# A change to a kernel

A Trainium2 kernel in raw Bass. Each change is traced through the code before it is run; then its result is given, and at the end why.

## The inputs

From the reference program:

~~~python
D_MODEL = 1024
BATCH = 1
SEQ = 512
DEPTH = 1
GRID_W = 64
CTX_LEN = 256
HEAD_DIM = 64
ATTN_Q_HEADS = 8
ATTN_KV_HEADS = 2
ATTN_GROUP = ATTN_Q_HEADS // ATTN_KV_HEADS
WINDOW = 128
ATTN_BLOCK = 128
ROPE_BASE = 10000.0
DN_HEADS = 8
DN_HEAD_DIM = 64
CONV_W = 3
CHUNK = 64
N_DIR = 2
D_FF = 4 * D_MODEL
EPS = 1e-6
NEG_INF = -1e30
ATTN_WIDTH = ATTN_Q_HEADS * HEAD_DIM
KV_WIDTH = ATTN_KV_HEADS * HEAD_DIM
DN_WIDTH = DN_HEADS * DN_HEAD_DIM
IN_SPLITS = (ATTN_WIDTH, KV_WIDTH, KV_WIDTH, DN_WIDTH, DN_WIDTH, DN_WIDTH, DN_WIDTH,
             N_DIR * DN_HEADS, N_DIR * DN_HEADS, D_MODEL, D_MODEL)
IN_WIDTH = 4 * DN_WIDTH + ATTN_WIDTH + 2 * KV_WIDTH + 2 * N_DIR * DN_HEADS + 2 * D_MODEL
DEPTH_2 = 2
POOL_WIDTH = 512
POOL_WINDOWS = (2, 4, 8, 16)
POOL_GROUPS = len(POOL_WINDOWS)
POOL_GC = POOL_WIDTH // POOL_GROUPS
N_HEADS = 4
V_DIM = 2 * HEAD_DIM
QK_WIDTH = N_HEADS * 2 * HEAD_DIM
ATTN_WIDTH_2 = N_HEADS * V_DIM
MIX_WIDTH = POOL_WIDTH + ATTN_WIDTH_2
def setup_inputs(seed=0):
    out = dict(first_inputs(seed))
    for name, value in second_inputs(seed + 1).items():
        if name != "x":
            out[name + "_2"] = value
    return out
def setup_inputs(seed=0):
    import zlib
    import numpy as np
    out = dict(_drawn_inputs(seed))
    spreads = {}
    factors = {'ctx': 3.89,
     'g_norm1': 2.672,
     'q_norm_g': 8.0,
     'k_norm_g': 8.0,
     'attn_sink': 8.0,
     'dn_norm_g': 5.29,
     'g_mix_2': 7.854,
     'g_mlp_2': 4.124,
     'lam_q2_2': 5.594,
     'g_subln_2': 22.165}
    for name, (base, spread) in spreads.items():
        noise = np.random.default_rng([zlib.crc32(name.encode()), seed]).standard_normal(out[name].shape)
        drawn = base * np.exp(spread * noise) if base else spread * noise
        out[name] = __import__('jax').numpy.asarray(drawn.astype(out[name].dtype))
    for name, factor in factors.items():
        out[name] = (out[name] * factor).astype(out[name].dtype)
    return out
~~~

## The kernel

This version passes the check below. Parts that the changes do not touch are left out, as marked.

~~~python
# ... lines 1 to 4 stand in the diff
F32 = mybir.dt.float32
F32R = mybir.dt.float32r
BF16 = mybir.dt.bfloat16
ALU = mybir.AluOpType
ACT = mybir.ActivationFunctionType
AXX = mybir.AxisListType.X
P = 128
KT = 8
T = 512
TC = 256
# ... lines 15 to 20 stand in the diff
          ("sel", 32))
CONSTS2 = (("perm2", 128), ("edge", 64))
CW = sum(w for _, w in CONSTS)
CW2 = sum(w for _, w in CONSTS2)
PAR1 = (("c", 16), ("bada", 48), ("gn1", 8), ("gn2", 8), ("qg", 1), ("kg", 1), ("sink", 8), ("convw", 36),
        ("alog", 1), ("dtb", 1), ("dng", 1))
PAR2 = (("c", 16), ("bada", 48), ("gmix", 8), ("gmlp", 8), ("spool", 4), ("gsub", 1), ("lam", 4), ("gfin", 8))
PW1 = sum(w for _, w in PAR1)
PW2 = sum(w for _, w in PAR2)
def offsets(fields):
    at, out = 0, {}
    for n, w in fields:
        out[n] = (at, w)
        at += w
    return out
class Sig:
    def __init__(self, handle):
        self.handle, self.n, self.at, self.counting = handle, 0, {}, True
    def __call__(self, name=None, by=1):
        self.n += by
        self.at[name] = self.n
        return self.handle, by
    def also(self, name):
        self.at[name] = self.n
    def __getitem__(self, name):
        return self.handle, self.at.get(name, 0) if self.counting else self.at[name]
    def prev(self):
        return self.handle, self.n
# ... lines 49 to 51 left out
class Banks:
    def __init__(self, views, by):
        self.views, self.by, self.at = views, by, {}
        self.restart()
    def restart(self):
        self.n, self.tenant, self.use = 0, [None] * 8, range(8)
    def take(self, name, among=None, width=1):
        among = list(among or self.use)
        b = among[self.n % len(among)]
        self.n += 1
        old = {self.tenant[x] for x in range(b, b + width)} - {None}
        for x in range(b, b + width):
            self.tenant[x] = name
        self.at[name] = b
        return [s[o] for o in sorted(old, key=str) for s in self.by if o in s.at]
# ... lines 67 to 69 left out
    def two(self, name):
        return self.views[self.at.get(name, 0) // 2]
def build(nc, I, out):
    ctx = ExitStack()
    with ctx:
        sigs = []
        def sig(name):
            sigs.append(Sig(ctx.enter_context(nc.semaphore(name))))
            return sigs[-1]
        hi, lo = sig("piece_hi"), sig("piece_lo")
        acc = sig("tensor_done")
# ... lines 81 to 85 left out
        def sb(name, shape, dt=F32, stack=ctx):
            return stack.enter_context(nc.sbuf_tensor(name, shape, dt))
        raw = sb("raw", [P, RAWN, 4096])
        ws = sb("ws", [P, WSN, 2, 1024], F32R)
        hh = sb("hh", [P, 2, KT, T], F32R)
# ... lines 91 to 97 left out
        rs = sb("rs", [P, T])
        sq = sb("sq", [P, 2, T])
        mi = sb("mi", [P, 8])
        REST = 18432
# ... lines 102 to 106 left out
        ar, = region([("ar", [P, REST], F32)])
        hc1, = region([("hc1", [P, 2, KT, TC], F32R)])
# ... lines 109 to 111 left out
        _, _, g2, gc2 = region([("pad_a", [P, KT, TC], F32), ("pad_b", [P, 2, KT, TC], F32R),
                                ("g2", [P, 2, KT, T], F32R), ("gc2", [P, 2, KT, TC], F32R)])
        psum = [ctx.enter_context(nc.psum_tensor(f"ps{i}", [P, 1024], F32)) for i in range(4)]
        ps = Banks(psum, (act, dve))
# ... lines 116 to 123 left out
        def Q(name):
            a, w = po[name]
            return par1[:, a:a + w]
# ... lines 127 to 131 left out
        def pair(tile, k, sl=slice(None)):
            return tile[:, 0, k, sl], tile[:, 1, k, sl]
        def of(tile, at=0, sl=slice(None)):
# ... lines 135 to 174 left out
        for i in range(4):
            dense(f"w1{i}", I["w_1"][i])
            if i == 0:
                att = hold("att")
# ... lines 179 to 216 left out
        def w_of(n):
            _, _, _, pk, pc = pieces[n]
            return [ws[:, n % WSN, h, 0:pk * pc].rearrange("p (k c) -> p k c", k=pk) for h in range(2)]
        def sync_loads(e):
            for name, k, src, w, before in loads:
                if before in final:
                    e.wait_ge(*lo[final[before]])
# ... lines 224 to 228 left out
        def split_hi(e, upto):
            while done["hi"] <= min(upto, len(pieces) - 1):
                n = done["hi"]
                done["hi"] += 1
                e.wait_ge(*raw_in[pieces[n][1]][pieces[n][0]])
                if n >= WSN:
                    e.wait_ge(*acc["used", n - WSN])
                e.activation(w_of(n)[0], pieces[n][2], ACT.Copy).then_inc(*hi(n))
        def split_lo(e, upto):
            while done["lo"] <= min(upto, len(pieces) - 1):
                n = done["lo"]
                done["lo"] += 1
                e.wait_ge(*hi[n])
                h, l = w_of(n)
                e.tensor_tensor(l, pieces[n][2], h.bitcast(F32), ALU.subtract).then_inc(*lo(n))
# ... lines 244 to 265 left out
        def table(e, n):
            e.add_instruction(mybir.InstLoadActFuncSet(
                name=nc.get_next_instruction_name(), act_func_set_id=n,
                engine=mybir.EngineType.Activation, ins=[], outs=[]))
# ... lines 270 to 313 left out
        def act_ada(e, i):
# ... lines 315 to 317 left out
            e.activation(ada_row, ps["ada", i], ACT.Copy).then_inc(*act(("ada", i)))
        def dve_ada(e, i):
            _, blk, l = adas[i]
            o = mods[:, l, 4 * blk:4 * blk + 4, :]
            bias = (Q2("bada", l - 1) if l else Q("bada"))[:, 4 * blk:4 * blk + 4]
            e.wait_ge(*acc["adaT", i])
            e.reduce_sum(o, ps["adaT", i].rearrange("p (m g j) -> p m j g", m=4, g=4)[:, :, 0:2, :], AXX).then_inc(
                *dve(("adaT", i)))
            e.wait_ge(*dve.prev())
            e.tensor_tensor(o, o, bias.rearrange("p (m o) -> p m o", o=1).to_broadcast([P, 4, 2]), ALU.add).then_inc(
                *dve(("mod", i)))
        def dve_gain(e, o, m, part_, j, g):
            e.scalar_tensor_tensor(o, m[:, part_ * 8:part_ * 8 + 8, j], 1.0, g, ALU.add, ALU.mult).then_inc(*dve())
        def act_square(e, tag, k, x, bufs):
            if k > 1:
                e.wait_ge(*dve[tag, "sum", k - 1])
            e.activation(bufs[min(k, 1)], x, ACT.Square).then_inc(*act((tag, "sq", k)))
        def dve_square_sum(e, tag, k, bufs):
            e.wait_ge(*act[tag, "sq", k])
            if k > 1:
                e.wait_ge(*dve[tag, "sum", k - 1])
            e.tensor_tensor(bufs[0], bufs[0], bufs[1], ALU.add).then_inc(*dve((tag, "sum", k)))
        def pe_stat(e, tag, n, bufs, among=None):
            for t in ps.take((tag, "st"), among):
                e.wait_ge(*t)
            e.wait_ge(*dve[tag, "sum", KT - 2])
            e.matmul(ps[tag, "st"][:, 0:n], ones[:, :], bufs[0], start=True, stop=False)
            e.wait_ge(*act[tag, "sq", KT - 1])
            e.matmul(ps[tag, "st"][:, 0:n], ones[:, :], bufs[1], start=False, stop=True).then_inc(*acc((tag, "st")))
        def act_root(e, name, o, src, scale):
            e.activation(o, src, ACT.Ln, scale=scale, bias=eps[0:o.shape[0], :]).then_inc(*act(name))
            e.wait_ge(*act.prev())
            e.activation(o, o, ACT.Exp, scale=-0.5).then_inc(*act((name, "root")))
# ... lines 351 to 358 left out
        def act_norm(e, tag, bv, dst, bufs):
            for k in range(KT):
                e.wait_ge(*dve[tag, "y", k])
                e.activation(dst[:, 0, k, :], bufs[k % 4], ACT.Identity, bias=bv(k)).then_inc(*act((tag, "hi", k)))
        def dve_norm(e, tag, x, r, av, bv, dst, bufs, stats=None):
            e.wait_ge(*act[stats or tag, "rs"])
            e.wait_ge(*dve.prev())
            for k in range(KT + 2):
# ... lines 367 to 371 left out
                if k >= 2:
                    e.wait_ge(*act[tag, "hi", k - 2])
                    e.scalar_tensor_tensor(dst[:, 1, k - 2, :], bufs[(k - 2) % 4], bv(k - 2),
                                           dst[:, 0, k - 2, :].bitcast(F32), ALU.add, ALU.subtract).then_inc(
                        *dve((tag, k - 2)))
        def act_head(e, name, dst, src, s, square, waits=()):
# ... lines 378 to 394 left out
        def dve_head_scale(e, name, dst, g, r):
            e.wait_ge(*act[(name, "bd"), "root"])
            e.scalar_tensor_tensor(dst, dst, g, r, ALU.mult, ALU.mult).then_inc(*dve((name, "scaled")))
        def pe_head_turn(e, name, n, dst, perm, ready):
# ... lines 399 to 401 left out
            e.matmul(ps[name, "pm"][:, 0:n], C(perm), dst, start=True, stop=True).then_inc(*acc((name, "pm")))
        def dve_head_turn(e, name, n, dst, tables, r):
            e.wait_ge(*acc[name, "pm"])
            e.wait_ge(*dve.prev())
            e.tensor_tensor(r, ps[name, "pm"][:, 0:n], tables[:, 1, 0:n], ALU.mult).then_inc(*dve((name, "pm")))
            e.tensor_tensor(dst, dst, tables[:, 0, 0:n], ALU.mult).then_inc(*dve())
            e.wait_ge(*dve.prev())
            e.tensor_tensor(dst, dst, r, ALU.add).then_inc(*dve((name, "end")))
        YA = REST - 2048
# ... lines 411 to 415 left out
        kT, kTc = part(4096, 4, T), part(6144, 4, TC)
        qT = part(7168, 4, T)
        vT, vTc = part(9216, 4, T), part(11264, 4, TC)
# ... lines 419 to 421 left out
        ya = qa = part(YA, 4, T)
# ... lines 423 to 478 left out
        convs = [(f"w1{i}", n, m, base + m, t, tc) for i, n, base, t, tc in
# ... lines 480 to 482 left out
        def tensor_qkv(e):
# ... lines 484 to 501 left out
            acc.also(("used", 2))
            for m in range(4):
                pe_tile(e, 3 + m, [(("q", m), of(hh), T, None)])
# ... lines 505 to 507 left out
                    pe_head_sum(e, ("q", m - 1), T, sq[:, 0, :])
            for i in range(2):
                pe_conv(e, i)
                pe_head_turn(e, ("q", 2 + i), T, qa[:, 2 + i, :], "perm1", dve[("q", 2 + i), "scaled"])
                if i == 0:
                    pe_head_sum(e, ("q", 3), T, sq[:, 0, :])
        def pe_conv(e, i):
            _, n, m, j, t, tc = convs[i]
# ... lines 516 to 521 stand in the diff
        def dve_conv(e, n, m, j, k, dst):
            w, src, c = Q("convw"), ps[n, m, k], dst.shape[1]
            e.wait_ge(*act["conv", n, m, k])
            e.scalar_tensor_tensor(dst[:, 1:c], src[:, 0:c - 1], w[:, j:j + 1], dst[:, 1:c], ALU.mult,
                                   ALU.add).then_inc(*dve())
            e.wait_ge(*dve.prev())
            e.scalar_tensor_tensor(dst[:, 0:c - 1], src[:, 1:c], w[:, 24 + j:25 + j], dst[:, 0:c - 1], ALU.mult,
                                   ALU.add).then_inc(*dve((n, m, k)))
        ab_x = [(("ab0"), abr[0:48, 0:T], T), (("ab1"), abr[0:48, T:T + TC], TC)]
        ab_s = [sq[0:48, 0, 0:T], rs[0:48, 0:TC]]
        ea, qg8 = mi[0:32, 1:2], mi[:, 6:7]
        def scalar_qkv(e):
            split_hi(e, 2)
            act_head(e, "k", ka, ps["k"][:, 0:T], sq[:, 0, :], True, [dve["c1", KT - 1]])
            act_head(e, "kc", kac, ps["kc"][:, 0:TC], s_kc, True)
            split_hi(e, 3)
            for name, at, n in (("v", 0, 4), ("vc", 4, 2)):
                e.wait_ge(*acc[name])
                e.activation(va[:, at:at + n, :].rearrange("p t n -> p (t n)"), ps[name][:, 0:n * 128],
                             ACT.Copy).then_inc(*act(name))
            act_head_root(e, "k", T, sq[:, 1, :])
            act_head_root(e, "kc", TC, r_kc)
            e.activation(ea, Q("alog")[0:32, :], ACT.Exp).then_inc(*act("ea"))
            split_hi(e, 4)
            for i, (name, x, n) in enumerate(ab_x):
                e.wait_ge(*acc[name])
                e.activation(x, ps[name][0:48, 0:n], ACT.Identity, bias=Q("dtb")[0:48, :]).then_inc(*act(name))
                if i == 0:
                    e.wait_ge(*acc["k", "bd"])
                e.wait_ge(*act.prev())
                e.activation(ab_s[i], x, ACT.Abs).then_inc(*act())
                e.wait_ge(*act.prev())
                e.activation(ab_s[i], ab_s[i], ACT.Exp, scale=-1.0).then_inc(*act())
                e.wait_ge(*act.prev())
                e.activation(ab_s[i], ab_s[i], ACT.Ln, bias=1.0).then_inc(*act((name, "sp")))
                e.wait_ge(*dve[name, "min"])
                e.activation(x[32:48, :], x[32:48, :], ACT.Exp).then_inc(*act((name, "beta")))
# ... lines 559 to 564 left out
            for i in range(2):
                if i == 1:
                    act_head_root(e, ("q", 3), T, sq[:, 1, :])
                act_conv_tile(e, i)
        def act_conv_tile(e, i):
            _, n, m, j, t, tc = convs[i]
            split_hi(e, min(7 + i + 2, 18))
            act_conv(e, n, m, j, 0, t[:, m, :])
            if tc is not None:
                act_conv(e, n, m, j, 1, tc[:, m, :])
        def vector_qkv(e):
            split_lo(e, 3)
            dve_head_scale(e, "k", ka, Q("kg"), sq[:, 1, :])
            dve_head_scale(e, "kc", kac, Q("kg"), r_kc)
            dve_head_turn(e, "k", T, ka, cs1, rs[:, :])
# ... lines 580 to 586 stand in the diff
                e.wait_ge(*act[name, "sp"])
                e.scalar_tensor_tensor(x[32:48, :], x[32:48, :], 0.0, s[32:48, :], ALU.min, ALU.subtract).then_inc(
                    *dve())
                e.scalar_tensor_tensor(x[0:32, :], x[0:32, :], 0.0, s[0:32, :], ALU.max, ALU.add).then_inc(
                    *dve((name, "min")))
                e.wait_ge(*dve.prev())
                e.tensor_scalar(x[0:32, :], x[0:32, :], ea, None, ALU.mult).then_inc(*dve((name, "g")))
            for m in range(4):
                split_lo(e, 3 + m + 2)
                if m > 0:
                    dve_head_scale(e, ("q", m - 1), qa[:, m - 1, :], qg8, sq[:, 1, :])
                if m > 1:
                    dve_head_turn(e, ("q", m - 2), T, qa[:, m - 2, :], cs1, rs[:, :])
# ... lines 600 to 604 left out
        def dve_conv_tile(e, i):
            _, n, m, j, t, tc = convs[i]
            split_lo(e, min(7 + i + 2, 18))
            dve_conv(e, n, m, j, 0, t[:, m, :])
            if tc is not None:
                dve_conv(e, n, m, j, 1, tc[:, m, :])
        def meet(e, own, stage):
            own.also(("end", stage))
            for s in (acc, act, dve, pool):
                if s is not own or s is not acc:
                    e.wait_ge(*s["end", stage])
        pbuf = [att[:, i * 640:(i + 1) * 640] for i in range(2)]
        ptb = [att[:, 1280 + i * 640:1920 + i * 640].rearrange("p (j q) -> p j q", j=5) for i in range(4)]
        mb = att[:, 3840:4032].bitcast(BF16).rearrange("p (i n) -> p i n", i=3)
        identb, maskb = mb[:, 0, :], mb[:, 1:3, :]
        items = [(qb, t4, p) for qb in range(4) for t4 in range(4) for p in range(2)]
# ... lines 621 to 636 stand in the diff
            return 256 + 128 * len(keys_of(items[i][0]))
        def head_of(i):
            return items[i][1] + 4 * items[i][2]
        def small_of(i):
            return [mvec[:, 24 + (i % 4) * 4 + k:25 + (i % 4) * 4 + k] for k in range(4)]
        def pe_attention_scores(e, i):
            qb, t4, p = items[i]
            sl = halves(p)
            q = qa[sl, t4, qb * 128:qb * 128 + 128]
            for t in ps.take(("a1s", i), (PAIRS[i % 2],), 2):
                e.wait_ge(*t)
            o = ps.two(("a1s", i))
            kbs = keys_of(qb)
            for j, kb in enumerate(kbs):
                oj = o[:, 256 + j * 128:384 + j * 128]
                if kb != qb:
                    e.matmul(oj, identb, maskb[:, 0 if kb < qb else 1, :], start=True, stop=False)
                e.matmul(oj, q, ka[sl, kb * 128:kb * 128 + 128], start=kb == qb, stop=True)
            e.matmul(o[:, 0:256], q, kac[sl, :], start=True, stop=True).then_inc(*acc(("a1s", i)))
        def pe_attention_turn(e, i):
            e.wait_ge(*dve["a1p", i])
            for t in ps.take(("a1t", i), (PAIRS[i % 2],), 2):
                e.wait_ge(*t)
            o = ps.two(("a1t", i))
            for j in range(width_of(i) // 128):
                m = e.transpose(o[:, j * 128:j * 128 + 128], pbuf[i % 2][:, j * 128:j * 128 + 128], C("ident"))
            m.then_inc(*acc(("a1t", i)))
        def pe_attention_out(e, i, half):
            qb, t4, _ = items[i]
            kbs, nt = keys_of(qb), width_of(i) // 128
            if half == 0:
                if t4 == 0:
                    for t in ps.take(("a1o", qb), (4,)):
                        e.wait_ge(*t)
                e.wait_ge(*act["a1t", i])
            for j in (range(2), range(2, nt))[half]:
                for p in range(2):
                    vt = va[:, 4 + j, halves(p)] if j < 2 else va[:, kbs[j - 2], halves(p)]
                    m = e.matmul(ps["a1o", qb][halves(p), t4 * 128:t4 * 128 + 128], vt, ptb[(i - 1 + p) % 4][:, j, :],
                                 start=j == 0, stop=j == nt - 1)
            if half:
# ... lines 678 to 774 stand in the diff
            if s < 4:
# ... lines 776 to 786 stand in the diff
                    for p in range(2):
# ... lines 788 to 823 stand in the diff
        def pe_tokens(e, i):
            src, srcc, _, n2 = turned[i]
            for t in ps.take(("tok", i)):
                e.wait_ge(*t)
            for half in range(2):
                n = 2 * n2 + half
                tl, at = (src, n * 64) if n < 8 else (srcc, (n - 8) * 64)
                for r in range(4):
                    c = (half * 4 + r) * 64
                    for sl in (halves(0), halves(1)):
                        m = e.matmul(ps["tok", i][sl, c:c + 64], tl[sl, r, at:at + 64], C("i64")[sl, :], start=True,
                                     stop=True)
            m.then_inc(*acc(("tok", i)))
# ... lines 837 to 843 stand in the diff
                    a = 4 + i // 2
# ... lines 845 to 851 stand in the diff
                e.matmul(ps["l2", i][:, 0:n], C("bd"), s2[i % 2][:, 0:n], start=True, stop=True).then_inc(
                    *acc(("l2", i)))
                if i % 4 == 3:
                    a = 7 + i // 4
                    pe_ada(e, a)
                    pe_ada_t(e, a - 1)
            pe_ada_t(e, 9)
            meet(e, acc, "unit")
# ... lines 860 to 876 stand in the diff
                act_root(e, ("l2", i), rt[i % 2][:, 0:n], ps["l2", i][:, 0:n], 1.0)
                if i % 4 == 3:
                    act_ada(e, 7 + i // 4)
            meet(e, act, "unit")
            for i in range(6, 12, 2):
# ... lines 882 to 896 stand in the diff
                e.wait_ge(*acc["tok", i])
# ... lines 898 to 909 stand in the diff
            dve_ada(e, 9)
            meet(e, dve, "unit")
            for i in range(7, 12, 2):
                e.wait_ge(*acc["tok", i])
                e.tensor_copy(token_rows(i), ps["tok", i]).then_inc(*dve(("tok", i)))
        X3 = "p (x v) -> p x v"
        sA, sX, sXt, sV, sIT, sE = (ar[:, 9216 + i * 512:9728 + i * 512].rearrange(X3, x=8) for i in range(6))
        sKt, sR, sU, sT2 = (scr[:, i * 512:(i + 1) * 512].rearrange(X3, x=8) for i in range(4))
        oacc = scr[:, 2048:4096].rearrange("p (n r v) -> p n r v", n=8, r=4)
        sVb = sq[:, 1, :].rearrange(X3, x=8)
        sS = ar[:, 3072:3584].rearrange(X3, x=8)
        sD = ar[:, 3584:4096].rearrange(X3, x=8)
# ... lines 922 to 933 left out
        def mine(d):
# ... lines 935 to 960 left out
        def pe_delta(e, s, ph, d):
            A, X, Xt, V, IT, E, Kt, R, U, T2, Vb, S, D = mine(d)
            n, latent = chunk_of(s, d), s >= 4
            kt_, at = (kT, n * 64) if n < 8 else (kTc, (n - 8) * 64)
# ... lines 965 to 1027 left out
        def dve_delta(e, s, ph, d):
# ... lines 1029 to 1031 left out
            if ph == 0:
                e.tensor_tensor(D, i64b, rowb(Gc, s, d), ALU.mult).then_inc(*dve(("D", s, d)))
            elif ph == 1:
                e.wait_ge(*acc["g", s, d])
                e.tensor_tensor(D, rowb(Gc, s, d), head4(("g", s, d)), ALU.subtract).then_inc(*dve(("g", s, d)))
                e.wait_ge(*dve.prev())
                e.tensor_tensor(E, D, both(mst[:, d:d + 1, :]), ALU.add).then_inc(*dve(("E", s, d)))
                if latent:
                    if s > 4:
                        e.wait_ge(*acc["io", s - 1, d])
                    e.tensor_tensor(IT, both(mic[:, d:d + 1, :]), D, ALU.subtract).then_inc(*dve(("ITa", s, d)))
# ... lines 1043 to 1045 left out
                e.wait_ge(*dve.prev())
                e.tensor_tensor(A, A, rowb(bet, s, d), ALU.mult).then_inc(*dve(("A", s, d)))
            elif ph == 2:
# ... lines 1049 to 1054 left out
                e.wait_ge(*dve.prev())
                e.tensor_tensor(Xt, i64b, V, ALU.subtract).then_inc(*dve(("Xt", s, d, 0)))
            elif 3 <= ph < 13:
# ... lines 1058 to 1061 left out
                else:
                    e.wait_ge(*acc["z", s, d, l])
                    e.tensor_tensor(Xt, Xt, head4(("z", s, d, l)), ALU.subtract).then_inc(*dve(("z", s, d, l)))
                    dve.also(("Xt", s, d, l))
                    if l < 5:
                        e.wait_ge(*acc["z2", s, d, l])
                        e.tensor_tensor(X, X, head4(("z2", s, d, l)), ALU.subtract).then_inc(*dve(("z2", s, d, l)))
            elif ph == 13:
                e.wait_ge(*acc["ks", s, d])
                e.tensor_tensor(R, head4(("ks", s, d)), rowb(beG, s, d), ALU.mult).then_inc(*dve(("ks", s, d)))
                e.wait_ge(*dve.prev())
                e.wait_ge(*pool["Vb", s, d])
                e.tensor_tensor(R, Vb, R, ALU.subtract).then_inc(*dve(("R", s, d)))
# ... lines 1075 to 1079 left out
            elif ph == 14:
                e.wait_ge(*acc["u", s, d])
                e.tensor_tensor(S, S, rowb(egl, s, d), ALU.mult).then_inc(*dve(("Sg", s, d)))
            elif ph == 15:
                e.wait_ge(*acc["d", s, d])
                e.wait_ge(*dve["Sg", s, d])
                e.tensor_tensor(S, S, head4(("d", s, d)), ALU.add).then_inc(*dve(("d", s, d)))
                if latent:
                    e.wait_ge(*acc["io", s, d])
                    e.tensor_tensor(T2, T2, head4(("io", s, d)), ALU.add).then_inc(*dve(("io", s, d)))
        def scalar_delta(e):
            meet(e, act, "tokens")
            for i, (s, ph, d) in enumerate(turns):
                A, X, Xt, V, IT, E, Kt, R, U, T2, Vb, S, D = mine(d)
                if ph == 1:
                    e.wait_ge(*dve["E", s, d])
                    e.activation(heads(E), heads(E), ACT.Exp).then_inc(*act(("E", s, d)))
                    if s >= 4:
                        e.wait_ge(*dve["ITa", s, d])
                        e.activation(heads(IT), heads(IT), ACT.Exp).then_inc(*act(("IT", s, d)))
                elif ph == 14:
                    e.wait_ge(*acc["u", s, d])
                    e.activation(heads(U), ps["u", s, d][:, 0:256], ACT.Copy).then_inc(*act(("u", s, d)))
# ... lines 1103 to 1107 left out
        def gpsimd_delta(e):
            meet(e, pool, "tokens")
            before = load_before["scr"]
            e.wait_ge(*(lo[final[before]] if before in final else acc[before]))
            e.memset(sS.rearrange("p x v -> p (x v)"), 0.0).then_inc(*pool("S"))
            for s, ph, d in turns:
                A, X, Xt, V, IT, E, Kt, R, U, T2, Vb, S, D = mine(d)
                n = chunk_of(s, d)
                if ph == 1:
                    if s:
                        e.wait_ge(*acc["d", s - 1, d])
                    e.tensor_tensor(Kt, ktok[:, n, :, :], rowb(tail, s, d), ALU.mult).then_inc(*pool(("Kt", s, d)))
# ... lines 1120 to 1122 left out
                elif ph == 2:
                    e.wait_ge(*dve["A", s, d])
                    e.tensor_tensor(X, A, both(lv[:, 0:1, :]), ALU.mult).then_inc(*pool())
                    e.wait_ge(*pool.prev())
# ... lines 1127 to 1325 left out
        def second(l):
# ... lines 1327 to 1422 left out
            def tensor_in2(e):
# ... lines 1424 to 1432 left out
                for kh in range(4):
# ... lines 1434 to 1436 left out
                    for i in range(6):
# ... lines 1438 to 1440 left out
                        src, at = (hc2, i * 128) if i < 2 else (hh, (i - 2) * 128)
# ... lines 1442 to 1509 left out
            def dve_pool(e, m, j):
                w, win = (T, TC)[j], 2 << m
                ed = C("edge").rearrange("p (g e) -> p g e", g=4)
                two, cur = pool_two(j), pool_up(j)
# ... lines 1514 to 1551 left out
            def scalar_mix(e):
                meet(e, act, (l, "in"))
                for m in range(4):
                    for j in range(1 if last else 2):
                        dst, src = split_mix(m, j)
                        e.activation(dst[:, 0, m, :], src, ACT.Copy).then_inc(*act((l, "mix", m, j)))
            def vector_mix(e):
                meet(e, dve, (l, "in"))
                for m in range(4):
                    for j in range(1 if last else 2):
                        dst, src = split_mix(m, j)
# ... lines 1563 to 1568 left out
            def pe_scores2(e, i):
                kind, qb, t4 = jobs[i]
# ... lines 1571 to 1588 left out
            def pe_out2(e, i):
                kind, qb, t4 = jobs[i]
# ... lines 1591 to 1624 left out
            def act_soft2(e, i):
                n, sm = cols_of(i), small2(i)
                for p in range(2):
# ... lines 1628 to 1632 left out
                    e.activation((e_buf[i % 2], e_second)[p][:, 0:n], ps.two((l, "s2", i, p))[:, 0:n], ACT.Exp,
                                 scale=0.125, bias=sm[:, 2 * p:2 * p + 1],
                                 accum_out=sm[:, 2 * p + 1:2 * p + 2]).then_inc(*act((l, "s2", i, p)))
# ... lines 1636 to 1647 left out
            def norm2_dst(b):
                kind, qb, _ = jobs[4 * b]
                dst = hc2 if kind else hh
# ... lines 1651 to 1677 left out
            def vector_attention2(e):
                for i in range(nj):
                    n, sm = cols_of(i), small2(i)
                    for p in range(2):
                        nm = sm[:, 2 * p:2 * p + 1]
# ... lines 1683 to 1812 left out
        with nc.Block() as block:
            @block.tensor
            def _(e):
                tensor_program(e)
            @block.vector
            def _(e):
                vector_program(e)
            @block.scalar
            def _(e):
                scalar_program(e)
            @block.gpsimd
            def _(e):
                gpsimd_program(e)
            @block.sync
            def _(e):
# ... lines 1828 to 1869 left out
def kernel(**inputs):
# ... lines 1871 to 1873 left out
    def tiles(w, cols=512):
# ... lines 1875 to 1886 left out
    aq, ak, av, dq, dk, dv, dz, da, db, ga, gd = (w[:, a:b] for a, b in zip(cut[:-1], cut[1:]))
# ... lines 1888 to 1900 left out
    def rows(v, at=0):
# ... lines 1902 to 1927 left out
    arrays, I = {}, {}
# ... lines 1929 to 1931 left out
        I[name] = nc.dram_tensor(f"in_{name}", a.shape, F32, kind="ExternalInput").ap()
# ... lines 1933 to 1936 left out
~~~

## The check

Each version is built for the chip and then run in the instruction-level simulator with its race detector on. The run must end, and the outputs must be finite and agree with the reference within bounds. A version can fail by a data race, a semaphore race, a deadlock, NaN or inf, wrong values, a read of memory that it has not written, or a refusal by the build. The simulator fills memory that was never written with NaN and refuses most reads of bytes that still belong to an earlier tile.

## Change 1, to the kernel above

~~~diff
--- before.py
+++ after.py
@@ -1,4 +1,5 @@
 from contextlib import ExitStack
+from itertools import cycle
 import numpy as np
 import concourse.bass as bass
 from concourse import mybir
@@ -15,6 +16,7 @@
 EPS = 1e-6
 SET_EXP_LN = 6
 SET_SIGMOID = 2
+SET_EXP_TANH = 0
 NEG = -1e30
 CONSTS = (("ident", 128), ("bd", 128), ("perm1", 128), ("trif", 128), ("trib", 128),
           ("mprev", 128), ("mnext", 128), ("i64", 64), ("mstrict", 128), ("mincl", 128), ("lvl", 6 * 64),
@@ -516,6 +518,7 @@
             pe_tile(e, 7 + i, streams(n, m, tc is not None))
         def act_conv(e, n, m, j, k, dst):
             w = Q("convw")
+            e.wait_ge(*dve["convw"])
             e.wait_ge(*acc[n, m, k])
             e.activation(dst, ps[n, m, k][:, 0:dst.shape[1]], ACT.Identity, scale=w[:, 12 + j:13 + j]).then_inc(
                 *act(("conv", n, m, k)))
@@ -580,7 +583,8 @@
             e.wait_ge(*act["ea"])
             e.tensor_scalar(ea, ea, -1.0, None, ALU.mult).then_inc(*dve())
             e.tensor_scalar(qg8, Q("qg"), 0.125, None, ALU.mult).then_inc(*dve("qg8"))
-            e.wait_ge(*dve["qg8"])
+            e.tensor_scalar(Q("convw"), Q("convw"), 0.5, None, ALU.mult).then_inc(*dve("convw"))
+            e.wait_ge(*dve["convw"])
             split_lo(e, 4)
             for i, (name, x, n) in enumerate(ab_x):
                 s = ab_s[i]
@@ -621,16 +625,35 @@
         NI = len(items)
         PAIRS = (0, 2, 4)
         nsink = mvec[:, 56:64]
-        def attention_turns():
-            tiles = list(range(2, len(convs)))
-            for k, i in enumerate(range(-1, NI + 3)):
-                yield "step", i
-                if k % 4 == 3 and tiles:
-                    yield "conv", tiles.pop(0)
-                if k == 8:
-                    yield "gates", 0
-            for i in tiles:
-                yield "conv", i
+        flows = [(i, g) for i, c in enumerate(convs) for g in range(1 if c[5] is None else 2)]
+        FIRST = 4
+        sg = [ar[:, 14592 + i * 512:15104 + i * 512] for i in range(2)]
+        def flow(f):
+            i, g = flows[f]
+            _, n, m, j, t, tc = convs[i]
+            return n, m, j, g, (tc if g else t)[:, m, :]
+        def attention_steps():
+            parts = [(f, k) for f in range(FIRST, len(flows)) for k in range(KT)]
+            todo = sum(1 if flows[f][1] else 2 for f, _ in parts)
+            steps, given, spent = [], 0, 0
+            for n in range(NI + 4):
+                mine = []
+                if n >= 1 and n not in (9, 11):
+                    spent += 1
+                while given < len(parts) and \
+                        sum(1 if flows[f][1] else 2 for f, _ in parts[:given]) * 30 < todo * spent:
+                    mine.append(parts[given])
+                    given += 1
+                steps.append(mine)
+            assert given == len(parts)
+            ended = {f: n for n, mine in enumerate(steps) for f, k in mine if k == KT - 1}
+            at = {what: {n: [f for f in ended if ended[f] + late == n] for n in range(NI + 8)}
+                  for what, late in (("conv", 1), ("taps", 2), ("tanh", 3), ("silu", 4))}
+            for f in range(FIRST):
+                at["tanh"][1 + f].append(f)
+                at["silu"][2 + f].append(f)
+            for n in range(NI + 8):
+                yield n - 1, steps[n] if n < len(steps) else [], {what: at[what][n] for what in at}
         def keys_of(qb):
             return list(range(max(0, qb - 1), min(4, qb + 2)))
         def width_of(i):
@@ -678,97 +701,150 @@
                 m.then_inc(*acc(("a1u", i)))
                 if t4 == 3:
                     acc.also(("a1o", qb))
+        def pe_flow_part(e, f, k, banks):
+            i, g = flows[f]
+            n, m, _, _, dst = flow(f)
+            if k == 0:
+                if g == 0:
+                    e.wait_ge(*hi[7 + i])
+                    e.wait_ge(*lo[7 + i])
+                for t in ps.take((n, m, g), (next(banks),)):
+                    e.wait_ge(*t)
+            lh, ll = (w[:, k, :] for w in w_of(7 + i))
+            rh, rl = pair(hc1 if g else hh, k)
+            o = ps[n, m, g][:, 0:TC if g else T]
+            e.matmul(o, lh, rh, start=k == 0, stop=False)
+            e.matmul(o, lh, rl, start=False, stop=False)
+            x = e.matmul(o, ll, rh, start=False, stop=k == KT - 1)
+            if k == KT - 1:
+                x.then_inc(*acc((n, m, g)))
+                if f == len(flows) - 1 or flows[f + 1][0] != i:
+                    acc.also(("used", 7 + i))
         def tensor_attention(e):
-            ps.use = range(5, 8)
+            banks = cycle((5, 6, 7))
             e.wait_ge(*dve["mb"])
             e.wait_ge(*dve[("q", 3), "end"])
-            for what, i in attention_turns():
-                if what == "conv":
-                    pe_conv(e, i)
-                elif what == "gates":
+            for i, parts, _ in attention_steps():
+                if 0 <= i - 1 < NI:
+                    pe_attention_turn(e, i - 1)
+                if 3 <= i < NI + 3:
+                    if i % 2:
+                        pe_attention_out(e, i - 2, 0)
+                    else:
+                        pe_attention_out(e, i - 3, 1)
+                for f, k in parts[:1]:
+                    pe_flow_part(e, f, k, banks)
+                if i + 1 < NI:
+                    pe_attention_scores(e, i + 1)
+                for f, k in parts[1:]:
+                    pe_flow_part(e, f, k, banks)
+                if i == 8:
                     tensor_gates(e)
-                else:
-                    if 0 <= i - 1 < NI:
-                        pe_attention_turn(e, i - 1)
-                    if i >= 3:
-                        if i % 2:
-                            pe_attention_out(e, i - 2, 0)
-                        else:
-                            pe_attention_out(e, i - 3, 1)
-                    if i + 1 < NI:
-                        pe_attention_scores(e, i + 1)
+                if i == 10:
+                    tensor_decays(e)
             acc.also("att")
-            ps.use = range(8)
-        def act_attention_step(e, i):
-            j = i - 1
-            if 0 <= j < NI:
-                n = width_of(j)
-                e.wait_ge(*acc["a1t", j])
-                if j >= 4:
-                    e.wait_ge(*acc["a1u", j - 4 + (j + 1) % 2])
-                e.activation(ptb[j % 4].rearrange("p j q -> p (j q)")[:, 0:n], ps.two(("a1t", j))[:, 0:n],
-                             ACT.Copy).then_inc(*act(("a1t", j)))
-            j = i + 1
-            if j < NI:
-                n, h = width_of(j), head_of(j)
-                nm, su, es, rc = small_of(j)
-                e.wait_ge(*dve["a1m", j])
-                if j >= 2:
-                    e.wait_ge(*acc["a1t", j - 2])
-                e.activation(pbuf[j % 2][:, 0:n], ps.two(("a1s", j))[:, 0:n], ACT.Exp, bias=nm,
-                             accum_out=su).then_inc(*act(("a1s", j)))
-                e.activation(es, Q("sink")[:, h:h + 1], ACT.Exp, bias=nm).then_inc(*act(("a1e", j)))
+        def act_attention_turned(e, j):
+            n = width_of(j)
+            e.wait_ge(*acc["a1t", j])
+            if j >= 4:
+                e.wait_ge(*acc["a1u", j - 4 + (j + 1) % 2])
+            e.activation(ptb[j % 4].rearrange("p j q -> p (j q)")[:, 0:n], ps.two(("a1t", j))[:, 0:n],
+                         ACT.Copy).then_inc(*act(("a1t", j)))
+        def act_attention_exp(e, j):
+            n, h = width_of(j), head_of(j)
+            nm, su, es, rc = small_of(j)
+            e.wait_ge(*dve["a1m", j])
+            if j >= 2:
+                e.wait_ge(*acc["a1t", j - 2])
+            e.activation(pbuf[j % 2][:, 0:n], ps.two(("a1s", j))[:, 0:n], ACT.Exp, bias=nm,
+                         accum_out=su).then_inc(*act(("a1s", j)))
+            e.activation(es, Q("sink")[:, h:h + 1], ACT.Exp, bias=nm).then_inc(*act(("a1e", j)))
+        def act_silu(e, f):
+            n, m, _, g, dst = flow(f)
+            e.wait_ge(*dve[n, m, g])
+            if f > 1:
+                e.wait_ge(*dve["silu", f - 2])
+            else:
+                e.wait_ge(*dve[("q", 3), "end"])
+            e.activation(sg[f % 2][:, 0:dst.shape[1]], dst, ACT.Tanh).then_inc(*act(("silu", f)))
+        def dve_silu(e, f):
+            n, m, _, g, dst = flow(f)
+            e.wait_ge(*act["silu", f])
+            e.scalar_tensor_tensor(dst, sg[f % 2][:, 0:dst.shape[1]], 1.0, dst, ALU.add, ALU.mult).then_inc(
+                *dve(("silu", f)))
+        def piece_after(f):
+            return 7 + flows[f][0] + 3 if f == len(flows) - 1 or flows[f + 1][0] != flows[f][0] else 0
         def scalar_attention(e):
-            for what, i in attention_turns():
-                if what == "conv":
-                    act_conv_tile(e, i)
-                elif what == "gates":
+            table(e, SET_EXP_TANH)
+            split_hi(e, 11)
+            for i, parts, late in attention_steps():
+                if 0 <= i - 1 < NI:
+                    act_attention_turned(e, i - 1)
+                for f in late["tanh"]:
+                    act_silu(e, f)
+                for f in late["conv"]:
+                    n, m, j, g, dst = flow(f)
+                    act_conv(e, n, m, j, g, dst)
+                if i + 1 < NI:
+                    act_attention_exp(e, i + 1)
+                for f in late["conv"]:
+                    split_hi(e, min(piece_after(f), 18))
+                if i == 11:
                     scalar_gates(e)
-                else:
-                    act_attention_step(e, i)
-        def dve_attention_step(e, i):
-            j = i + 1
-            if j < NI:
-                nm, su, es, rc = small_of(j)
-                h = head_of(j)
-                e.wait_ge(*acc["a1s", j])
-                if j >= 4:
-                    e.wait_ge(*dve["a1p", j - 4])
-                e.reduce_max(nm, ps.two(("a1s", j))[:, 0:width_of(j)], AXX).then_inc(*dve())
-                e.wait_ge(*dve.prev())
-                e.tensor_scalar(nm, nm, -1.0, nsink[:, h:h + 1], ALU.mult, ALU.min).then_inc(*dve(("a1m", j)))
-            if 0 <= i < NI:
-                nm, su, es, rc = small_of(i)
-                pb = pbuf[i % 2][:, 0:width_of(i)]
-                e.wait_ge(*act["a1e", i])
-                e.tensor_tensor(su, su, es, ALU.add).then_inc(*dve())
-                e.wait_ge(*dve.prev())
-                e.reciprocal(rc, su).then_inc(*dve())
-                e.wait_ge(*dve.prev())
-                e.tensor_scalar(pb, pb, rc, None, ALU.mult).then_inc(*dve(("a1p", i)))
-            if i >= 3 and i % 2 == 0 and items[i - 3][1] == 3:
-                qb = items[i - 3][0]
-                e.wait_ge(*acc["a1o", qb])
-                e.tensor_copy(ya[:, :, qb * 128:qb * 128 + 128],
-                              ps["a1o", qb].rearrange("p (t q) -> p t q", t=4)).then_inc(*dve(("a1o", qb)))
+        def dve_attention_max(e, j):
+            nm, su, es, rc = small_of(j)
+            h = head_of(j)
+            e.wait_ge(*acc["a1s", j])
+            if j >= 4:
+                e.wait_ge(*dve["a1p", j - 4])
+            e.reduce_max(nm, ps.two(("a1s", j))[:, 0:width_of(j)], AXX).then_inc(*dve())
+            e.wait_ge(*dve.prev())
+            e.tensor_scalar(nm, nm, -1.0, nsink[:, h:h + 1], ALU.mult, ALU.min).then_inc(*dve(("a1m", j)))
+        def dve_attention_weights(e, i):
+            nm, su, es, rc = small_of(i)
+            pb = pbuf[i % 2][:, 0:width_of(i)]
+            e.wait_ge(*act["a1e", i])
+            e.tensor_tensor(su, su, es, ALU.add).then_inc(*dve())
+            e.wait_ge(*dve.prev())
+            e.reciprocal(rc, su).then_inc(*dve())
+            e.wait_ge(*dve.prev())
+            e.tensor_scalar(pb, pb, rc, None, ALU.mult).then_inc(*dve(("a1p", i)))
         def vector_attention(e):
             e.wait_ge(*lo[final[load_before["att"]]])
             e.tensor_copy(mb[:, 0, :], C("ident")).then_inc(*dve())
             e.tensor_copy(mb[:, 1, :], C("mprev")).then_inc(*dve())
             e.tensor_copy(mb[:, 2, :], C("mnext")).then_inc(*dve("mb"))
             e.tensor_scalar(nsink, Q("sink"), -1.0, None, ALU.mult).then_inc(*dve("nsink"))
+            split_lo(e, 11)
             e.wait_ge(*dve["nsink"])
-            for what, i in attention_turns():
-                if what == "conv":
-                    dve_conv_tile(e, i)
-                elif what == "gates":
+            for i, parts, late in attention_steps():
+                if 0 <= i < NI:
+                    dve_attention_weights(e, i)
+                for f in late["silu"]:
+                    dve_silu(e, f)
+                if i + 1 < NI:
+                    dve_attention_max(e, i + 1)
+                if 3 <= i < NI + 3 and i % 2 == 0 and items[i - 3][1] == 3:
+                    qb = items[i - 3][0]
+                    e.wait_ge(*acc["a1o", qb])
+                    e.tensor_copy(ya[:, :, qb * 128:qb * 128 + 128],
+                                  ps["a1o", qb].rearrange("p (t q) -> p t q", t=4)).then_inc(*dve(("a1o", qb)))
+                for f in late["taps"]:
+                    n, m, j, g, dst = flow(f)
+                    dve_conv(e, n, m, j, g, dst)
+                for f in late["conv"]:
+                    split_lo(e, min(piece_after(f), 18))
+                if i == 9:
                     vector_gates(e)
-                else:
-                    dve_attention_step(e, i)
+                if i == 11:
+                    vector_decays(e)
+                if i == 12:
+                    vector_gated(e)
         gate = rs[:, 0:192].rearrange("p (s b d r) -> p s b d r", s=12, b=2, d=2)
         sel = C("sel").rearrange("p (q b d r) -> p q b d r", q=2, b=2, d=2)
         Gc, eG, tail, egl, beG = (sq[:, 0, 96 * i:96 * i + 96].rearrange("p (s x) -> p s x", s=12) for i in range(5))
         bet = rs[:, 192:288].rearrange("p (s x) -> p s x", s=12)
+        ps_gate, ps_decay = psum[0][:, 640:832], psum[0][:, 832:1024]
         def flat(v):
             return v.rearrange("p s x -> p (s x)")
         def chunk_of(s, d):
@@ -776,11 +852,9 @@
                 return 8 + (s if d == 0 else 3 - s)
             return s - 4 if d == 0 else 11 - s
         def tensor_gates(e):
-            for t in ps.take("gate"):
-                e.wait_ge(*t)
             e.wait_ge(*act["ab1", "beta"])
             e.wait_ge(*dve["ab1", "g"])
-            pg = ps["gate"][:, 0:192].rearrange("p (s b d r) -> p s b d r", s=12, b=2, d=2)
+            pg = ps_gate.rearrange("p (s b d r) -> p s b d r", s=12, b=2, d=2)
             for s in range(12):
                 for d in range(2):
                     at = chunk_of(s, d) * 64
@@ -788,36 +862,36 @@
                         m = e.matmul(pg[halves(p), s, :, d, :], abr[0:48, at:at + 64], sel[0:48, p, :, d, :], start=True,
                                      stop=True)
             m.then_inc(*acc("gate"))
-            for t in ps.take("decay"):
-                e.wait_ge(*t)
-            gcp = ps["decay"][:, 0:96].rearrange("p (s d r) -> p s d r", s=12, d=2)
-            glp = ps["decay"][:, 96:192].rearrange("p (s d r) -> p s d r", s=12, d=2)
+        def tensor_decays(e):
+            gcp = ps_decay[:, 0:96].rearrange("p (s d r) -> p s d r", s=12, d=2)
+            glp = ps_decay[:, 96:192].rearrange("p (s d r) -> p s d r", s=12, d=2)
             e.wait_ge(*dve["gate"])
             e.matmul(gcp[:, :, 0, :], C("trif"), gate[:, :, 0, 0, :], start=True, stop=True)
             e.matmul(gcp[:, :, 1, :], C("trib"), gate[:, :, 0, 1, :], start=True, stop=True)
             e.matmul(glp, C("bd"), gate[:, :, 0, :, :], start=True, stop=True).then_inc(*acc("decay"))
         def scalar_gates(e):
             e.wait_ge(*dve["decay"])
-            e.activation(flat(egl), ps["decay"][:, 96:192], ACT.Exp).then_inc(*act("decay"))
+            e.activation(flat(egl), ps_decay[:, 96:192], ACT.Exp).then_inc(*act("decay"))
             e.activation(flat(tail), flat(tail), ACT.Exp).then_inc(*act("tail"))
             e.activation(flat(eG), flat(Gc), ACT.Exp).then_inc(*act("eG"))
         def vector_gates(e):
             e.wait_ge(*acc["gate"])
             e.wait_ge(*dve[("q", 3), "end"])
-            e.tensor_copy(rs[:, 0:192], ps["gate"][:, 0:192]).then_inc(*dve("gate"))
+            e.tensor_copy(rs[:, 0:192], ps_gate).then_inc(*dve("gate"))
+        def vector_decays(e):
             e.wait_ge(*acc["decay"])
-            e.tensor_copy(flat(Gc), ps["decay"][:, 0:96]).then_inc(*dve("Gc"))
+            e.tensor_copy(flat(Gc), ps_decay[:, 0:96]).then_inc(*dve("Gc"))
             e.wait_ge(*dve["Gc"])
-            e.tensor_tensor(flat(tail), ps["decay"][:, 96:192], flat(Gc), ALU.subtract).then_inc(*dve("decay"))
+            e.tensor_tensor(flat(tail), ps_decay[:, 96:192], flat(Gc), ALU.subtract).then_inc(*dve("decay"))
             e.tensor_copy(bet.rearrange("p s (d r) -> p s d r", d=2), gate[:, :, 1, :, :]).then_inc(*dve("bet"))
+        def vector_gated(e):
             e.wait_ge(*dve["bet"])
             e.wait_ge(*act["eG"])
             e.tensor_tensor(flat(beG), flat(bet), flat(eG), ALU.mult).then_inc(*dve("beG"))
-        sg = [ar[:, i * 512:(i + 1) * 512] for i in range(4)]
         s2 = [ar[:, 2048 + i * 512:2560 + i * 512] for i in range(2)]
         rt = [ar[:, 3072 + i * 512:3584 + i * 512] for i in range(2)]
-        unit = [(kT, m, T) for m in range(4)] + [(qT, m, T) for m in range(4)] + [(kTc, m, TC) for m in range(4)]
-        silu = [(vT, m, T) for m in range(4)] + [(vTc, m, TC) for m in range(4)] + unit
+        unit = [f for f in range(len(flows)) if flow(f)[0] != "dv"]
+        last_v = max(f for f in range(len(flows)) if flow(f)[0] == "dv")
         ktok = ar[:, 0:3072].rearrange("p (n r v) -> p n r v", n=12, r=4)
         vtok = ar[:, 13056:16128].rearrange("p (n r v) -> p n r v", n=12, r=4)
         turned = [(src, srcc, dst, n2) for src, srcc, dst in ((vT, vTc, vtok), (kT, kTc, ktok)) for n2 in range(6)]
@@ -837,7 +911,7 @@
         def token_rows(i):
             return turned[i][2][:, 2 * turned[i][3]:2 * turned[i][3] + 2, :, :].rearrange("p n r v -> p (n r v)")
         def tensor_unit(e):
-            e.wait_ge(*dve["silu", 7])
+            e.wait_ge(*dve["silu", last_v])
             for i in range(6):
                 pe_tokens(e, i)
                 if i % 2 == 1:
@@ -845,7 +919,8 @@
                     pe_ada(e, a)
                     if a > 4:
                         pe_ada_t(e, a - 1)
-            for i, (_, _, n) in enumerate(unit):
+            for i, f in enumerate(unit):
+                n = flow(f)[4].shape[1]
                 for t in ps.take(("l2", i)):
                     e.wait_ge(*t)
                 e.wait_ge(*dve["l2q", i])
@@ -860,17 +935,13 @@
             for i in range(6, 12):
                 pe_tokens(e, i)
         def scalar_unit(e):
-            table(e, SET_SIGMOID)
-            for i, (tl, m, n) in enumerate(silu):
-                if i > 3:
-                    e.wait_ge(*dve["silu", i - 4])
-                e.activation(sg[i % 4][:, 0:n], tl[:, m, :], ACT.Sigmoid).then_inc(*act(("silu", i)))
             table(e, SET_EXP_LN)
             for i in (0, 2, 4):
                 e.wait_ge(*acc["tok", i])
                 e.activation(token_rows(i), ps["tok", i], ACT.Copy).then_inc(*act(("tok", i)))
                 act_ada(e, 4 + i // 2)
-            for i, (_, _, n) in enumerate(unit):
+            for i, f in enumerate(unit):
+                n = flow(f)[4].shape[1]
                 e.wait_ge(*acc["l2", i])
                 if i > 1:
                     e.wait_ge(*dve["l2n", i - 2])
@@ -882,15 +953,14 @@
                 e.wait_ge(*acc["tok", i])
                 e.activation(token_rows(i), ps["tok", i], ACT.Copy).then_inc(*act(("tok", i)))
         def dve_unit_square(e, i):
-            tl, m, n = unit[i]
+            x = flow(unit[i])[4]
             if i > 1:
                 e.wait_ge(*acc["l2", i - 2])
-            e.wait_ge(*dve["silu", 8 + i])
-            e.tensor_tensor(s2[i % 2][:, 0:n], tl[:, m, :], tl[:, m, :], ALU.mult).then_inc(*dve(("l2q", i)))
+            else:
+                e.wait_ge(*acc["att"])
+            e.wait_ge(*dve["silu", unit[i]])
+            e.tensor_tensor(s2[i % 2][:, 0:x.shape[1]], x, x, ALU.mult).then_inc(*dve(("l2q", i)))
         def vector_unit(e):
-            for i, (tl, m, n) in enumerate(silu):
-                e.wait_ge(*act["silu", i])
-                e.tensor_tensor(tl[:, m, :], tl[:, m, :], sg[i % 4][:, 0:n], ALU.mult).then_inc(*dve(("silu", i)))
             for i in range(2):
                 dve_unit_square(e, i)
             for i in (1, 3, 5):
@@ -898,12 +968,12 @@
                 e.tensor_copy(token_rows(i), ps["tok", i]).then_inc(*dve(("tok", i)))
                 if i > 1:
                     dve_ada(e, 3 + i // 2)
-            for i, (tl, m, n) in enumerate(unit):
+            for i, f in enumerate(unit):
                 if i + 2 < len(unit):
                     dve_unit_square(e, i + 2)
-                r = rt[i % 2][:, 0:n]
+                n, _, _, _, x = flow(f)
                 e.wait_ge(*act[("l2", i), "root"])
-                e.scalar_tensor_tensor(tl[:, m, :], tl[:, m, :], 0.125 if tl is qT else 1.0, r, ALU.mult,
+                e.scalar_tensor_tensor(x, x, 0.125 if n == "dq" else 1.0, rt[i % 2][:, 0:x.shape[1]], ALU.mult,
                                        ALU.mult).then_inc(*dve(("l2n", i)))
                 if i % 4 == 3:
                     dve_ada(e, 6 + i // 4)
~~~

### Trace

1. Hunks in order.
- Imports `cycle`; adds `SET_EXP_TANH = 0`.
- `act_conv` gains a wait on `dve["convw"]`.
- `vector_qkv` halves `Q("convw")` in place and waits on `dve["convw"]`.
- `attention_turns` becomes `attention_steps`; adds `flows`, `FIRST = 4`, and `sg` at `ar[14592:15616]` (two buffers).
- Adds `pe_flow_part` with banks cycling 5, 6, 7; `ps.use` is no longer narrowed; adds `act_silu` (Tanh) and `dve_silu`; the three attention programs are rewritten.
- `ps_gate` and `ps_decay` are fixed at `psum[0][:, 640:832]` and `[:, 832:1024]`, without `ps.take`.
- Gates split: PE at i = 8 and 10, DVE at 9, 11, 12, ACT at 11.
- The old `sg` and silu loops go; `unit` becomes flow indices; `last_v` added.
- `dve_unit_square` gains `acc["att"]` for i < 2.

2. Arithmetic. With halved taps, `dst` holds h = x/2. `dve_silu` gives (tanh(h) + 1)·h, which equals x·sigmoid(x). The Trainium skill, "ScalarE: Activation LUTs", lists exp and tanh in one set with copy and identity as fillers. Whether id 0 names that set is not printed. Between `table(e, SET_EXP_TANH)` and the reload of `SET_EXP_LN` only Exp, Tanh, Copy and Identity appear. The values agree.

3. Halving order. `act_conv` waits for `dve["convw"]` before reading the taps. `dve_conv` comes later on DVE, behind `e.wait_ge(*dve["convw"])`. That count also covers the earlier `qg8` increment, so the dropped wait is replaced. Both readers see halved taps.

4. Schedule. NI = 32. Pieces 7 to 18 give 12 tiles. The old `silu` list has v, k with context and q without, so 20 flows. `tensor_qkv` handles tiles 0 and 1. `FIRST = 4` fits if both have context; the order of `convs` is left out. `spent` reaches 30 at n = 32 (32 steps minus 9 and 11), so the last parts go at n = 32 or earlier, and silu at n ≤ 36 < 40. With weight 208 to spread, a step carries about 7 units. A T flow costs 16 and a TC flow 8, so no flow is shorter than one step.

5. Where gate and decay lie. `psum[0]` has 1024 fp32 columns, banks 0 and 1. Columns 640 to 1023 lie in bank 1. `PAIRS[i % 2]` uses only pairs 0 and 2, so even items take banks 0 and 1. `width_of` is 512 for qb = 0 and 3 and 640 for qb = 1 and 2. Items 8 to 23 therefore use columns 512 to 639 of bank 1. The bytes are disjoint from gate and decay, but the bank is shared. The Trainium skill, "PSUM — Partial Sum Buffer", states that two different engines on one bank and quadrant collide even at disjoint columns, and read against read. Every access to bank 1 must be ordered against the gate and decay accesses.

6. PE order. Turn of item j is at step j+1, scores of item j at step j−1. Step 7: scores(8). Step 8: turn(7), scores(9), gates. Step 9: turn(8), scores(10). Step 10: turn(9), scores(11), decays. Step 11: turn(10), scores(12). Step 12: turn(11), scores(13).

7. Gate write, end of step 8. Bank 1 holds `a1s` 8, read by DVE max(8) and ACT exp(8), both at step 7. Is the gate write behind them? Scores(9) takes pair 2 from `a1t` 7 and waits `act["a1t", 7]`, issued at ACT step 8, after exp(8). That count covers exp(8), which itself waited on `dve["a1m", 8]`. The write is ordered after both reads.

8. Gate read, DVE end of step 9. Before it, DVE runs max(10), waiting on `acc["a1s", 10]`, so PE writes of turn(8) and scores(10) are complete. The next PE write to bank 1 is decays, which waits `dve["gate"]`. ACT turned(8) precedes scores(10) through the take. That leaves ACT exp(10), also at step 9: `e.activation(pbuf[j % 2][:, 0:n], ps.two(("a1s", j))[:, 0:n], ACT.Exp, ...)` with n = 640. It reads columns 512 to 639 of bank 1 on all 128 partitions. Its waits are `dve["a1m", 10]` and `acc["a1t", 8]`.

9. What holds DVE after `a1m` 10 at step 9? The `a1o` copy needs an even i, so it is skipped. `late["taps"]` at n = 10 is empty too, so no `dve_conv` runs there. `split_lo` may wait on a `hi` issued after exp(10) at ACT step 9, if a flow that closes its tile ended at n = 9. At n = 9 `spent` stays 8, and the loop condition was already false at the end of n = 8, so no parts are given and none ends. `late["conv"]` at n = 10 (i = 9) is empty. `vector_gates` waits only `acc["gate"]` and `dve[("q", 3), "end"]`, both long met. So `e.tensor_copy(rs[:, 0:192], ps_gate)` starts right behind `a1m` 10, just as exp(10) is released. ACT and DVE then read bank 1 with no semaphore between them. The same page measured this ScalarE-read with VectorE-read pair as raising the collision.

10. Decay write, end of step 10. It follows scores(11), which waits `act["a1t", 9]`, issued after exp(10). Ordered. Its `start=True` clears bank bits, but no group is open in bank 1 then.

11. Decay reads, step 11. `vector_decays` follows max(12); ACT exp(12) reads 640 columns and is released by `a1m` 12. n = 11 gives no parts, so no `split_lo` wait intervenes at i = 11. The same unordered ACT-read with DVE-read recurs. The last copy of `bet` reads SBUF only.

12. `scalar_gates` reads `ps_decay[:, 96:192]` at the end of ACT step 11, after `dve["decay"]`. The next PE write to bank 1 is turn(12) at step 13, after scores(13), which waits `act["a1t", 11]` from ACT step 12. That count covers `act("decay")`. DVE max(14) comes later still. Ordered.

13. Flow banks. Each `ps.take` returns waits on `act` and `dve` under the old tenant name (n, m, g). `dve` holds it from the second tap. Flow f+3 starts at least a T flow and a TC flow after f ends, about three steps, and taps run two steps after the end. No cycle shows. The ACT read of the bank precedes `dve_conv` through `act["conv", ...]`.

14. `sg`. `ar[14592:15616]` lies below `YA = 16384` and inside `vtok` (13056 to 16128). `vtok` is written after `acc["tok", i]`; PE waits `dve["silu", last_v]`. The DVE copies follow all silus in its queue, and the `dve.prev()` wait in the last flow's `dve_conv` covers the last read of the first `sg` buffer. ACT copies follow all Tanh, but the last `dve_silu` read of `sg` has no printed wait before the ACT copy of token rows 4 (columns 15104 to 15616), unless a bank take or `act_ada` supplies one. Lines 411 to 415, 419 to 421 and 423 to 478, which place other tenants of `ar`, are left out. This is a possible later race.

15. Dependencies on pieces: `pe_flow_part` waits `hi` and `lo` of 7+i; splits run three pieces ahead and `("used", 7 + i)` is set at the tile's last flow. `WSN` is left out, so this cannot be counted.

16. Weighing. Values, the schedule assertion and the PE writes into bank 1 close on printed lines. The first fault is at step 9: the DVE read of `ps_gate` and the ACT exp of item 10 share bank 1 with nothing ordering them, and the pattern repeats at step 11. Both are reads of disjoint bytes, so the verdict rests on the collision rule covering reads, as the skill page states. The `sg` against `vtok` overlap ranks second. The forecast is a PSUM bank conflict reported as a data race.

Verdict before the run: it fails with a data race (chance of passing: 30 in 100).

### Result

The version failed with a data race.

~~~text
PsumBankConflict: PSUM bank conflict (core 0): Activation READ(ps0) and the earlier DVE READ(ps0) both use PSUM bank 1, partitions 0-31, and nothing orders them: the earlier instruction is DVE instruction #180 and engine Activation is only synchronized with DVE instructions through #179.
Prior Instruction I-18984 : DVE TensorCopy wait:S[vector_done]>=90 out=[dt.float32@rs_set:[[512, 128], [1, 192]]] in=[dt.float32@ps0_set+640:[[1024, 128], [1, 192]]]  update:S[vector_done]++1
Current Instruction I-24282 : ACT Activation wait:S[tensor_done]>=66 out=[dt.float32@raw_set+4096:[[12288, 128], [1, 640]], dt.float32@mvec_set+33:[[64, 128], [1, 1]]] in=[dt.float32@ps0_set:[[1024, 128], [1, 640]], dt.float32@mvec_set+32:[[64, 128], [1, 1]], 1, 0] func=ActivationFunctionType.Exp  update:S[scalar_done]++1
~~~

## Trying a fix

Steps 8, 9 and 11 found this fault: DVE #180 is the copy of columns 640 to 831 of ps0, and I-24282 is item 10's Exp over 640 columns. A repair must put each DVE read behind the Exp, `a1s` 10 and 12. Step 14's overlap also gets its missing wait.

~~~diff
--- before.py
+++ after.py
@@ -877,8 +877,10 @@
         def vector_gates(e):
             e.wait_ge(*acc["gate"])
+            e.wait_ge(*act["a1s", 10])
             e.wait_ge(*dve[("q", 3), "end"])
             e.tensor_copy(rs[:, 0:192], ps_gate).then_inc(*dve("gate"))
         def vector_decays(e):
             e.wait_ge(*acc["decay"])
+            e.wait_ge(*act["a1s", 12])
             e.tensor_copy(flat(Gc), ps_decay[:, 0:96]).then_inc(*dve("Gc"))
             e.wait_ge(*dve["Gc"])
@@ -936,4 +938,5 @@
                 pe_tokens(e, i)
         def scalar_unit(e):
+            e.wait_ge(*dve["silu", len(flows) - 1])
             table(e, SET_EXP_LN)
             for i in (0, 2, 4):
~~~

Exp of items 10 and 12 needs only `a1m` and an older turn, both issued before the new waits, so no cycle forms. All later bank 1 writes already follow those reads. The wait in `scalar_unit` needs only Tanh results that ACT has already issued, and it closes the `sg` overlap. The remaining risk is a second fault in the later flows or in left-out tenants of `ar`, which the early stop hid. Chance of passing: 77 in 100.

The patched version passed the check.

The run confirms that the version with all three waits passes; it was not run on a chip. The two `a1s` waits cure the fault and give up the overlap of the DVE gate and decay reads with the Exps of items 10 and 12. The `scalar_unit` wait was not tested alone, so its need is not proven; it holds back that unit's first ACT work. "needs only Tanh results" is false: DVE reaches the last silu behind its waits on PE, such as `acc["a1s", j]`. "needs only `a1m` and an older turn" is false in the same way: ACT reaches each Exp behind the earlier waits in its own queue. "A repair must put each DVE read behind the Exp" is too strict: the rule asks only that the two be ordered, either way round, or that they use different banks or quadrants.

## Why change 1 failed

The rule is in the Trainium skill, "PSUM — Partial Sum Buffer": two engines on one bank and quadrant collide, reads against reads and disjoint columns included. On a chip, overlapping reads raise status 1004 and mostly return wrong data.

Before the change `"gate"` and `"decay"` went through `ps.take` under `ps.use = range(5, 8)`. That kept them out of the banks of the scores and behind the old tenant's waits.

The trace in hindsight. Steps 8 and 9 decided it, naming the pair that the message reports.

Step 4 holds in its count: n = 1 to 32 less two gives 30. Step 5 is false for the odd items in "Items 8 to 23 therefore use columns 512 to 639 of bank 1": they take banks 2 and 3, so only the even items reach bank 1. Step 13 is false where it has the flow takes wait on `act` under the name (n, m, g): `act_conv` records `("conv", n, m, k)` there, never `(n, m, g)`, so for an old tenant of that name only `dve` gives a wait. The 20 flows and weight 208 were inferred from the old `silu` list, since `convs` is left out. Steps 14 and 15 rested in part on left-out lines.

The second conflict, at step 11, was never reported, because the failing run stopped at the first. The patched version orders that pair too. It also adds a wait for the `sg` against `vtok` overlap of step 14, but whether the overlap was a race is not shown.

To carry over. When a PSUM region is placed at fixed columns outside the bank allocator, work out its bank and list every access by another engine to that bank at its widest shape. Each cross-engine pair in the same bank and quadrant must be ordered by semaphores, directly or through a chain of them, reads at disjoint columns included.
